# A change to a kernel

A Trainium2 kernel in raw Bass. Each change is traced through the code before it is run; then its result is given, and at the end why.

## The inputs

From the reference program:

~~~python
D_MODEL = 1024
BATCH = 1
SEQ = 1024
DEPTH = 1
DEC_BATCH = 8
DEC_SEQ = 1
PAST_LEN = 4096
PAGE_SIZE = 128
MLA_HEADS = 8
MLA_NOPE = 64
MLA_ROPE = 32
MLA_VDIM = 64
MLA_Q_RANK = 256
MLA_KV_RANK = 128
MLA_SCALE = (MLA_NOPE + MLA_ROPE) ** -0.5
ROPE_THETA = 10000.0
Q_BLOCK = 128
GLA_HEADS = 4
GLA_DK = 64
GLA_DV = 128
GLA_GATE_RANK = 16
GLA_TAU = 16.0
GLA_CHUNK = 64
MLA_WIDTH = MLA_HEADS * MLA_VDIM
GLA_WIDTH = GLA_HEADS * GLA_DV
MIX_WIDTH = MLA_WIDTH + GLA_WIDTH
IN_SPLITS = (MLA_Q_RANK, MLA_KV_RANK, MLA_ROPE, MLA_WIDTH, GLA_HEADS * GLA_DK, GLA_HEADS * GLA_DK, GLA_WIDTH, GLA_GATE_RANK, GLA_WIDTH)
IN_WIDTH = MLA_Q_RANK + MLA_KV_RANK + MLA_ROPE + MLA_WIDTH + 2 * GLA_HEADS * GLA_DK + GLA_WIDTH + GLA_GATE_RANK + GLA_WIDTH
DEEPNORM_ALPHA = (2 * DEPTH) ** 0.25
DEEPNORM_BETA = (8 * DEPTH) ** -0.25
NORM_EPS = 1e-6
kernel_name = "hybrid_mla_gla_deepnorm_adaln_step"
F32 = jnp.float32
~~~

The reference program's inputs, by name, type and shape:

~~~text
x_prompt: float32 [1, 1024, 1024]
x_sample: float32 [8, 1, 1024]
cache_kv_latent: float32 [1, 320, 128, 128]
cache_k_rope: float32 [1, 320, 128, 32]
state_gla: float32 [1, 8, 4, 64, 128]
page_table: int32 [8, 32]
c_prompt: float32 [1, 1024]
c_sample: float32 [8, 1024]
w_ada: float32 [1, 1024, 3072]
b_ada: float32 [1, 3072]
w_in: float32 [1, 1024, 2480]
q_norm_g: float32 [1, 256]
w_uq: float32 [1, 256, 768]
kv_norm_g: float32 [1, 128]
w_uk: float32 [1, 128, 8, 64]
w_uv: float32 [1, 128, 8, 64]
w_gate_up: float32 [1, 16, 256]
b_gate: float32 [1, 256]
gla_norm_g: float32 [1, 4, 128]
w_out: float32 [1, 1024, 1024]
ln_g: float32 [1, 1024]
ln_b: float32 [1, 1024]
~~~

## The kernel

This version passes the check below. Parts that the changes do not touch are left out, as marked.

~~~python
from contextlib import ExitStack
import numpy as np
import concourse.bass as bass
from concourse import mybir
F32 = mybir.dt.float32
F32R = mybir.dt.float32r
I32 = mybir.dt.int32
U8 = mybir.dt.uint8
ALU = mybir.AluOpType
ACT = mybir.ActivationFunctionType
AX_X = mybir.AxisListType.X
P = 128
D = 1024
SEQ = 1024
NB = 8
PAST, PAGE = 4096, 128
H, NOPE, ROPE, VD = 8, 64, 32, 64
QK = NOPE + ROPE
QR, KVR = 256, 128
GH, DK, DV, GR = 4, 64, 128, 16
W_CQ, W_CKV, W_KR, W_GM, W_GQ, W_GK, W_GV, W_GL, W_GG, W_END = (
# ... lines 22 to 24 left out
MLA_SCALE = float(QK) ** -0.5
GLA_SCALE = float(DK) ** -0.5
# ... lines 27 to 34 stand in the diff
SUBS = PAGE // ROWS
PAGES = P // SUBS
# ... lines 37 to 40 left out
CN = 8432
NEG = -1.0e30
LN_EXP_SET = 6
def shape_constants():
# ... lines 45 to 50 left out
    sums = np.zeros((P, LEVELS + 1, P), np.float32)
# ... lines 52 to 60 left out
    low = np.stack([m[32 * g:32 * g + 32, WIDE:, 32 * g:32 * g + 32] for g in range(4)]).reshape(P, -1)
# ... lines 62 to 68 left out
    c["rope"] = np.ascontiguousarray(
        t.reshape(T + 1, P, 2, ROPE).transpose(1, 0, 2, 3)).astype(np.float32)
    fold = np.zeros((P, 32), np.float32)
    for g in range(4):
        for b in range(NB):
# ... lines 74 to 84 stand in the diff
    c["own"] = own
    own8 = np.zeros((NB, NB), np.float32)
    own8[np.arange(NB), np.arange(NB)] = 1
# ... lines 88 to 90 left out
def hybrid_step(nc, a, o):
    with ExitStack() as ctx:
        def sb(name, shape, dt=F32):
            return ctx.enter_context(nc.sbuf_tensor("s_" + name, shape, dt))
        def sem(name):
            return ctx.enter_context(nc.semaphore(name))
        def in_turn(*uses):
            views = []
            for name, shape, dt in uses[:-1]:
# ... lines 100 to 109 stand in the diff
        KTh = kt_buf[0:QK, :].rearrange("p (h s) -> p h s", h=H)
        w_out = kt_buf[:].rearrange("p (k n) -> p k n", k=KT)
        mixT = act_buf
        ident = sb("ident", [P, P])
        after = sb("after", [P, P])
        future = sb("future", [P, P])
        N_PAIRS = (LEVELS - WIDE) * 32
# ... lines 117 to 119 left out
        rope = sb("rope", [P, T + 1, 2, ROPE])
        fold = sb("fold", [P, 32])
        own = sb("own", [P, NB, NB])
# ... lines 123 to 129 stand in the diff
        g_q = sb("g_q", [P, QR])
        g_kv = sb("g_kv", [P, KVR])
# ... lines 132 to 138 stand in the diff
        banks = ctx.enter_context(nc.psum_tensor("banks", [P, 8, 512], F32))
        taken = [0]
        def carve(n, *dims, rows=P, at=None, region=None):
            region = C if region is None else region
            start = taken[0] if at is None else at
            taken[0] = start + n
            v = region[0:rows, start:start + n]
            if len(dims) > 1:
                names = "abcd"[:len(dims)]
                v = v.rearrange(f"p ({' '.join(names)}) -> p {' '.join(names)}",
# ... lines 149 to 177 stand in the diff
        lnss = carve(2)
        rstd = carve(2)
# ... lines 180 to 198 left out
        S = carve(2 * DV, 2, DV)
        assert taken[0] <= CN, taken[0]
        act_flat = act_buf[:].rearrange("p k s -> p (k s)")
        taken[0] = 0
        sums = carve((LEVELS + 1) * P, region=act_flat)
# ... lines 204 to 206 left out
        taken[0] = 0
# ... lines 208 to 217 left out
        taken[0] = 0
# ... lines 219 to 239 left out
        taken[0] = LAST * LAT
# ... lines 241 to 244 left out
        taken[0] = 0
# ... lines 246 to 256 left out
        idx = ctx.enter_context(nc.sbuf_tensor("s_idx", [P, NSTEPS], I32))
        taken[0] = 0
        state = carve(NB * 2 * DV, NB, 2, DV, region=kt_buf)
        s_kz = carve(NB * 256, NB, 256, rows=NB, region=kt_buf)
        taken[0] = 0
        latT = [carve(4 * 512, 4, 512) for _ in range(2)]
        kroT = [carve(4 * P, 4, P) for _ in range(2)]
# ... lines 264 to 270 stand in the diff
        s_la = carve(256, rows=NB)
# ... lines 272 to 277 left out
        taken[0] = 0
        w_out_hi = carve(KT * D, KT, D, region=z_parts)
        m_hi, m_lo = ([carve(KT * P, KT, P, region=z_parts) for _ in range(2)] for _ in range(2))
        taken[0] = 0
# ... lines 282 to 292 left out
        assert taken[0] <= CN, taken[0]
# ... lines 294 to 301 stand in the diff
        chain_a = sem("chain_a")
        x_transposed = sem("x_transposed")
        x_copied = sem("x_copied")
        c_transposed = sem("c_transposed")
        ada_used = sem("ada_used")
        sproj_part = sem("sproj_part")
# ... lines 308 to 315 stand in the diff
        w_ready = sem("w_ready")
        proj_done = sem("proj_done")
        proj_copied = sem("proj_copied")
        sproj_done = sem("sproj_done")
        sproj_copied = sem("sproj_copied")
        silu_done = sem("silu_done")
# ... lines 322 to 355 left out
        sums_in = sem("sums_in")
# ... lines 357 to 441 left out
        def V(j, h):
            return z[:, j, W_GQ + VD * h:W_GQ + VD * h + VD]
        def gT(i):
# ... lines 445 to 450 stand in the diff
        def hold(eng):
            eng.sem_inc(held, 1)
        CONSTS = [
            (ident[:], a["c_ident"]), (after[:], a["c_after"]),
            (future[:], a["c_future"]), (pairs_f, a["c_pairs"]), (rope[:], a["c_rope"]),
# ... lines 456 to 462 stand in the diff
            (gain[:], a["gla_norm_g"].rearrange("h v -> v h")),
            (g_q[:], a["q_norm_g"].to_broadcast([P, QR])),
            (g_kv[:], a["kv_norm_g"].to_broadcast([P, KVR])),
# ... lines 466 to 511 stand in the diff
                sp.dma_start(o["kr_prompt"][0, 0, P * t:P * t + P, :], kr96[t % 2][:, NOPE:QK]).then_inc(kv_out[t % 2], 16)
                sp.wait_ge(a_copied, 3 * t + 3)
                sp.dma_start(KTh[NOPE:QK, 1:H, P * t:P * t + P],
                             KTh[NOPE:QK, 0:1, P * t:P * t + P].to_broadcast([ROPE, H - 1, P])).then_inc(kr_in, 16)
            sp.wait_ge(S_ready, 2 * T)
            st_p = o["st_prompt"][0, 0].rearrange("(hp par) d e -> par d hp e", par=2)
            for par in range(2):
                sp.dma_start(st_p[par], S[64 * par:64 * par + 64, :, :]).then_inc(S_out, 16)
# ... lines 520 to 547 left out
            with sp.Fori(0, T - 1, 1) as t:
# ... lines 549 to 551 left out
                sp.dma_start(o["y_prompt"][0, bass.ds(t * P, P), :], y_t).then_inc(y_out, 16)
# ... lines 553 to 557 left out
            for s_ in kv_out:
                sp.wait_ge(s_, 16 * T)
        @block.gpsimd
        def _(pool):
# ... lines 562 to 574 stand in the diff
                nc.gpsimd.memset(v, 0.0).then_inc(padded, 1)
            nc.gpsimd.memset(glT, 1.0).then_inc(padded, 1)
            nc.gpsimd.memset(S, 0.0).then_inc(padded, 1)
            nc.gpsimd.memset(attm, 0.0).then_inc(padded, 1)
# ... lines 579 to 595 left out
            def gather(n):
                at = bass.IndirectOffsetOnAxis(ap=idx[:, n:n + 1], axis=0)
# ... lines 598 to 614 left out
            def low_mixed(t, u):
                pool.wait_ge(h_hi_ready, t + (2 * KT + 1))
                hold(pool)
                nc.gpsimd.tensor_tensor(m_lo[u], mixT[:, :, bass.ds(t * P, P)], m_hi[u], ALU.subtract).then_inc(m_staged, 1)
            for t in range(2):
                low_mixed(t, t)
            with pool.Fori(1, T // 2, 1) as j:
                for u in range(2):
# ... lines 623 to 672 stand in the diff
            n_a = 0
            def rms(t):
                n0 = n_a
                nc.scalar.activation(junk[:, 0:QR], z[:, t, W_CQ:W_CKV], ACT.Square, accum_out=ss[:, 0:1]).then_inc(chain_a, 1)
                nc.scalar.activation(junk[:, QR:QR + KVR], z[:, t, W_CKV:W_KR], ACT.Square, accum_out=ss[:, 1:2]).then_inc(chain_a, 1)
                act.wait_ge(chain_a, n0 + 2)
                nc.scalar.activation(lnss[:, 0:1], ss[:, 0:1], ACT.Ln, bias=eps_t[:], scale=1.0 / QR).then_inc(chain_a, 1)
                nc.scalar.activation(lnss[:, 1:2], ss[:, 1:2], ACT.Ln, bias=eps_t[:], scale=1.0 / KVR).then_inc(chain_a, 1)
                act.wait_ge(chain_a, n0 + 4)
# ... lines 682 to 708 left out
            def soft(t):
                n0 = n_a
# ... lines 711 to 715 left out
            def decay(t, c):
                hp, half = c % 2, c // 2
# ... lines 718 to 739 left out
            def o_stats(t):
                n0 = n_a
# ... lines 742 to 797 left out
            for s in range(len(STEPS) + LAG):
                if s < len(STEPS):
# ... lines 800 to 807 left out
                    nc.scalar.activation(Pm[s % 3][:, 0:w], score_bank(s)[:, 0:w], ACT.Exp, bias=nmx[:, s % 4:s % 4 + 1],
                                         scale=MLA_SCALE, accum_out=rsum[:, s % 4:s % 4 + 1]).then_inc(p_ready, 1)
# ... lines 810 to 893 left out
            def deviation(t, rows):
                act.wait_ge(y_var, t + 1)
                nc.scalar.activation(lr[0:rows, 0:1], bag[0:rows, 1:2], ACT.Ln, bias=eps_t[0:rows], scale=1.0).then_inc(chain_a, 1)
                act.wait_ge(chain_a, t + (n_a + 11))
                nc.scalar.activation(lr[0:rows, 1:2], lr[0:rows, 0:1], ACT.Exp, scale=-0.5).then_inc(y_rstd, 1)
            deviation(0, NB)
            deviation(1, P)
            with act.Fori(0, T // 2 - 1, 1) as j:
                for u in range(2):
                    act.wait_ge(y_proj, j * 2 + (u + 3))
                    hold(act)
                    high_mixed(j * 2 + (u + 2), u)
                    deviation(j * 2 + (u + 2), P)
# ... lines 907 to 964 stand in the diff
            dve.wait_ge(padded, 8)
            dve.wait_ge(masks_ready, 1)
            def norm_rows(t):
                n0 = n_d
# ... lines 969 to 1053 left out
            for k in range(-2, T + 1):
# ... lines 1055 to 1058 left out
                if k + 2 < T:
                    n_d = gate_parts(k + 2)
                    n_d = norm_rows(k + 2)
# ... lines 1062 to 1223 left out
            nc.vector.tensor_tensor(selw, wt.unsqueeze(3).to_broadcast([P, NB, SPLITS, 32]),
                                    sel[:].unsqueeze(1).unsqueeze(1).to_broadcast([P, NB, SPLITS, 32]), ALU.mult).then_inc(f_dm, 1)
# ... lines 1226 to 1229 left out
            dve.wait_ge(chain_d, n_d)
# ... lines 1231 to 1233 left out
            nc.vector.tensor_copy(oT_lat, banks[:, 4, 0:256].rearrange("p (f x) -> p f x", f=2)).then_inc(f_dm, 1)
            dve.wait_ge(p_pe, PREP["v"])
# ... lines 1236 to 1242 stand in the diff
            def norm_out(t, rows, gate, bk):
                v = slice(0, rows)
                at = lambda c: t * 5 + (n_d + c)
# ... lines 1246 to 1249 left out
                nc.vector.scalar_tensor_tensor(out=r_t[v], in0=x_t[v], scalar=ALPHA, in1=r_t[v], op0=ALU.mult, op1=ALU.add).then_inc(chain_d, 1)
                dve.wait_ge(chain_d, at(1))
# ... lines 1252 to 1258 left out
                nc.vector.tensor_scalar(y_t[v], r_t[v], bag[v, 0:1], lr[v, 1:2], ALU.subtract, ALU.mult).then_inc(chain_d, 1)
                dve.wait_ge(chain_d, at(4))
                nc.vector.tensor_tensor(y_t[v], y_t[v], g_ln[v], ALU.mult).then_inc(chain_d, 1)
                dve.wait_ge(chain_d, at(5))
                nc.vector.tensor_tensor(y_t[v], y_t[v], b_ln[v], ALU.add).then_inc(y_ready, 1)
            norm_out(0, NB, gateS, 4)
            with dve.Fori(0, T // 2, 1) as j:
                for u in range(2):
                    norm_out(j * 2 + (u + 1), P, gateP, 2 * u)
# ... lines 1268 to 1348 stand in the diff
            pe.wait_ge(padded, 8)
            def latent_rows(t):
# ... lines 1351 to 1355 left out
                nc.tensor.transpose(banks[0:QK, 6, 384:512], kr96[t % 2], ident[:]).then_inc(a_transposed, 1)
# ... lines 1357 to 1380 left out
            def decays(t, c):
                hp, half = c % 2, c // 2
# ... lines 1383 to 1416 left out
            def far_products(t):
# ... lines 1418 to 1424 left out
                for hp in range(2):
                    for blk in range(2):
                        for par in range(2):
                            rows, c0, at = slice(64 * par, 64 * par + 64), P * hp + 64 * blk, 96 - 32 * blk
# ... lines 1429 to 1473 left out
            for k in range(-2, T + 1):
# ... lines 1475 to 1501 left out
                    gated_columns(k - 1)
# ... lines 1503 to 1508 stand in the diff
                hp = p % 4
# ... lines 1510 to 1721 left out
            last.then_inc(sproj_done, 1)
# ... lines 1723 to 1727 left out
            def project_out(t, u, first):
                pe.wait_ge(m_staged, t + 1)
                if not first:
# ... lines 1731 to 1737 stand in the diff
                        for n, (m_, w_) in enumerate(((m_hi, w_out_hi), (m_hi, w_out_lo), (m_lo, w_out_hi))):
                            last = nc.tensor.matmul(banks[:, 2 * u + q, :], m_[u][:, k, :], w_[:, k, 512 * q:512 * q + 512],
# ... lines 1740 to 1778 left out
~~~

## The check

Each version is built for the chip and then run in the instruction-level simulator with its race detector on. The run must end, and the outputs must be finite and agree with the reference within bounds. A version can fail by a data race, a semaphore race, a deadlock, NaN or inf, wrong values, a read of memory that it has not written, or a refusal by the build. The simulator fills memory that was never written with NaN and refuses most reads of bytes that still belong to an earlier tile. The race detector takes semaphore waits and drains, with what follows from them, as order. Queue order serves between TensorE's matmuls and transposes, except in the row-tile case below; on another engine it does not order a compute instruction's write after an earlier compute instruction's read, whatever the distance. It also counts as data races, when nothing orders them, two engines on one PSUM bank and 32-partition quadrant, reads included; two matmuls from different row tiles of one tiling mode into one bank and quadrant; and two Pool instructions in which different Q7 cores both read or both write the same 16 partitions, the cores being counted from each operand's start partition. A wait on an engine's compute instruction covers its earlier compute instructions. Most reads of SBUF or PSUM bytes last written under another tensor's name are refused, padding included.

## Change 1, to the kernel above

~~~diff
--- before.py
+++ after.py
@@ -27,8 +27,9 @@
 TAU = 16.0
 T = SEQ // P
 KT = D // P
-CH = 248
-NCH = W_END // CH
+EDGES = (0, 448, 956, 1462, W_GG, W_GG + 256, W_END)
+NCH = len(EDGES) - 1
+HALF = SEQ // 2
 LEVELS = 7
 WIDE = 2
 ROWS = 16
@@ -74,11 +75,12 @@
             fold[32 * g + b, b] = 1
     c["fold"] = fold
     c["sel"] = (r[:, None] % H == np.arange(32)[None, :] % H).astype(np.float32)
-    g1 = np.zeros((64, 2, P + 32), np.float32)
+    g1 = np.zeros((P, 2, P + 32), np.float32)
     for ch in range(2):
-        g1[32 * ch + NB, ch, :P] = 1
-        for b in range(NB):
-            g1[32 * ch + b, ch, P + b] = 1
+        for part in (0, 64):
+            g1[part + 32 * ch + NB, ch, :P] = 1
+            for b in range(NB):
+                g1[part + 32 * ch + b, ch, P + b] = 1
     c["pick"] = g1
     own = np.zeros((P, NB, NB), np.float32)
     own[:, np.arange(NB), np.arange(NB)] = 1
@@ -100,10 +102,13 @@
                 with nc.sbuf_tensor("s_" + name, shape, dt) as v:
                     views.append(v)
             return views + [sb(*uses[-1])]
-        z_parts, z = in_turn(("out_parts", [P, KT * D + 4 * KT * P], F32R), ("z", [P, T, W_END], F32))
-        x_buf, h_hi, w_out_lo, kt_buf = in_turn(("x", [P, KT * SEQ], F32), ("h_hi", [P, KT, SEQ], F32R),
-                                                ("w_out_lo", [P, KT, D], F32R), ("kt", [P, H * SEQ], F32))
-        hT, h_lo, act_buf = in_turn(("hT", [P, KT, SEQ], F32), ("h_lo", [P, KT, SEQ], F32R), ("mixT", [P, KT, SEQ], F32))
+        z_parts, z_r, z = in_turn(("out_parts", [P, KT * D + 4 * KT * P], F32R), ("z_r", [P, T, W_END], F32R),
+                                  ("z", [P, T, W_END], F32))
+        x_buf, h_b, w_out_lo, kt_buf = in_turn(("x", [P, KT * SEQ], F32), ("h_b", [P, 2, KT, HALF], F32R),
+                                               ("w_out_lo", [P, KT, D], F32R), ("kt", [P, H * SEQ], F32))
+        h_a, act_buf = in_turn(("h_a", [P, 2, KT, HALF], F32R), ("mixT", [P, KT, SEQ], F32))
+        h_hi = [h_a[:, 0], h_b[:, 0]]
+        h_lo = [h_a[:, 1], h_b[:, 1]]
         C_parts, C = in_turn(("w_parts", [P, CN], F32R), ("temps", [P, CN], F32))
         zs = sb("zs", [NB, W_END])
         x_all = x_buf[:].rearrange("p (t d) -> p t d", t=T)
@@ -123,7 +128,7 @@
         own8 = sb("own8", [NB, NB])
         sub = sb("sub", [P, 1])
         sel = sb("sel", [P, 32])
-        w_uq = sb("w_uq", [P, 2, H * QK])
+        F, w_uq = in_turn(("front", [P, 2 * H * QK], F32), ("w_uq", [P, 2, H * QK], F32))
         w_uk = sb("w_uk", [P, H * NOPE])
         w_uv = sb("w_uv", [P, H * VD])
         w_gu = sb("w_gu", [GR + 1, GH * DK])
@@ -132,7 +137,7 @@
         b_gt = sb("b_gt", [P, GH * DK])
         g_gla = sb("g_gla", [P, GH * DV])
         gain = sb("gain", [P, GH])
-        modB = sb("modB", [64, 512])
+        modB = sb("modB", [P, 512])
         hsT = sb("hsT", [P, KT, 32])
         eps_t = sb("eps_t", [P, 1])
         mixTs = hsT
@@ -149,29 +154,36 @@
                                 **{k: d for k, d in zip(names, dims)})
             return v
         z_flat = z[:].rearrange("p t n -> p (t n)")
-        NADA = 6
-        ada_ring = [z_flat[:, i * 3 * D:(i + 1) * 3 * D] for i in range(NADA)]
+        ada_ring = [z_flat[:, 2 * D * k:2 * D * k + 2 * D] for k in range(KT)]
+        ada_gate = z[:, :, W_END - D:W_END]
+        H0, L0 = EDGES[1], EDGES[1] + HALF
+        taken[0] = KT * 2 * D
+        c_in = carve(D, rows=9, region=z_flat)
+        modA = carve(512, region=z_flat)
         taken[0] = 0
-        c_in = carve(D, rows=9)
-        c_act = carve(D, rows=9)
-        cT = carve(KT * 32, KT, 32)
-        x_s = carve(D, rows=NB)
-        xsT = carve(KT * NB, KT, NB)
-        b_adaA = carve(512)
-        b_adaB = carve(512)
-        modA = carve(512)
-        shT = carve(KT)
-        scT = carve(KT)
-        shsT = carve(KT * NB, KT, NB)
-        scsT = carve(KT * NB, KT, NB)
-        hs_tmp = carve(KT * NB, KT, NB)
-        pairs_f = carve(N_PAIRS)
-        assert taken[0] <= CN
-        assert taken[0] <= CN - KT * CH
-        w_hi = [carve(KT * CH, KT, CH, at=i * KT * CH, region=C_parts) for i in (0, 2)]
-        w_raw, w_lo = ([carve(KT * CH, KT, CH, at=i, region=reg) for i in (CN - KT * CH, KT * CH)]
-                       for reg in (C, C_parts))
-        zs_part = carve(CH, at=6100)
+        zs_part = carve(512, region=F)
+        cT = carve(KT * 32, KT, 32, region=F)
+        xsT = carve(KT * NB, KT, NB, region=F)
+        shT = carve(KT, region=F)
+        scT = carve(KT, region=F)
+        shsT = carve(KT * NB, KT, NB, region=F)
+        scsT = carve(KT * NB, KT, NB, region=F)
+        hs_tmp = carve(KT * NB, KT, NB, region=F)
+        pairs_f = carve(N_PAIRS, region=F)
+        assert taken[0] <= 2 * H * QK
+        h_raw = [z[:, k, H0:L0] for k in range(KT)]
+        x_s = z[0:NB, T - 1, L0 + EDGES[1]:L0 + EDGES[1] + D]
+        assert taken[0] <= 2 * H * QK and KT * 2 * D + D + 512 <= (T - 1) * W_END + L0
+        def in_C(at, c, parts):
+            w = EDGES[c + 1] - EDGES[c]
+            return carve(KT * w, KT, w, at=at, region=C_parts if parts else C)
+        n4 = KT * (EDGES[5] - EDGES[4])
+        A, B = 0, CN - 2 * n4
+        w_hi = [in_C(A, 0, True), z_r[:, :, EDGES[4]:EDGES[4] + EDGES[2] - EDGES[1]], z_r[:, :, EDGES[3]:EDGES[3] + EDGES[3] - EDGES[2]],
+                z_r[:, :, EDGES[4]:EDGES[4] + EDGES[4] - EDGES[3]], in_C(A, 4, True), in_C(B, 5, True)]
+        w_raw, w_lo = ([in_C(B, 0, parts), in_C(B, 1, parts), in_C(A, 2, parts), in_C(B, 3, parts),
+                        in_C(A + n4, 4, parts), in_C(B + n4, 5, parts)] for parts in (False, True))
+        w_lo[0] = z_r[:, :, L0:L0 + EDGES[1]]
         taken[0] = 0
         junk = carve(512)
         ss = carve(2)
@@ -264,7 +276,7 @@
         sq4 = carve(H * 4 * ROPE, H, 4, ROPE, rows=NB)
         s_junk = carve(512, rows=NB)
         s_gl = s_junk
-        pick = carve(2 * (P + 32), 2, P + 32, rows=64)
+        pick = carve(2 * (P + 32), 2, P + 32)
         s_zg = carve(256, rows=NB)
         s_zn = carve(256, rows=NB)
         s_zm = carve(256, rows=NB)
@@ -294,8 +306,11 @@
         const_in = sem("const_in")
         held = sem("held")
         x_in = [sem(f"x_in{i}") for i in range(2)]
-        ada_in = [sem(f"ada_in{i}") for i in range(6)]
-        w_in_in = [sem(f"w_in_in{i}") for i in range(2)]
+        ada_in = [sem(f"ada_in{i}") for i in range(KT)]
+        gate_in = sem("gate_in")
+        gate_used = sem("gate_used")
+        uq_in = sem("uq_in")
+        w_in_in = [sem(f"w_in_in{i}") for i in range(NCH)]
         padded = sem("padded")
         masks_ready = sem("masks_ready")
         chain_d = sem("chain_d")
@@ -308,8 +323,9 @@
         mod_ready = sem("mod_ready")
         modT_done = sem("modT_done")
         hs_ready = sem("hs_ready")
-        hf_ready = sem("hf_ready")
-        hf2_ready = sem("hf2_ready")
+        modT_ready = sem("modT_ready")
+        evac_a = sem("evac_a")
+        evac_d = sem("evac_d")
         h_hi_ready = sem("h_hi_ready")
         h_ready = sem("h_ready")
         w_hi_ready = sem("w_hi_ready")
@@ -445,6 +461,15 @@
             return z[:, i, W_GM:W_GQ].rearrange("p (h s) -> p h s", h=4)
         def score_bank(s):
             return banks[:, 2 * (s % 2):2 * (s % 2) + 2, :].rearrange("p b n -> p (b n)")
+        BY_DVE = (0, 3, 6)
+        BY_ACT = tuple(k for k in range(KT) if k not in BY_DVE)
+        def x_bank(half, k):
+            return (k if k < 7 else 1) if half == 0 else 2 + k % 6
+        def w_parts_ready(c, k):
+            return k + 1 if c == 0 else KT + 2 * (c - 1) + k // 4 + 1
+        def brought(eng, half, k):
+            mine, signal = (BY_DVE, evac_d) if k in BY_DVE else (BY_ACT, evac_a)
+            eng.wait_ge(signal, half * len(mine) + mine.index(k) + 1)
         lat_rows = a["cache_kv_latent"].rearrange("n (s r) d -> (n s) (r d)", r=ROWS)
         kro_rows = a["cache_k_rope"].rearrange("n (s r) d -> (n s) (r d)", r=ROWS)
         block = ctx.enter_context(nc.Block())
@@ -456,7 +481,6 @@
             (near[:], a["c_near"]),
             (own[:], a["c_own"]), (own8[:], a["c_own8"]), (sub[:], a["c_sub"]),
             (sel[:], a["c_sel"]),
-            (w_uq[:], a["w_uq"].rearrange("(k p) n -> p k n", p=P)),
             (w_uk[:], a["w_uk"].rearrange("r h n -> r (h n)")),
             (w_uv[:], a["w_uv"].rearrange("r h n -> r (h n)")),
             (w_gu[0:GR, :], a["w_gate_up"]), (w_gu[GR:GR + 1, :], a["b_gate"]),
@@ -466,46 +490,51 @@
             (b_gt[:], a["b_gate"].to_broadcast([P, GH * DK])),
             (g_gla[:], a["gla_norm_g"].rearrange("h v -> (h v)").unsqueeze(0).to_broadcast([P, GH * DV])),
         ]
-        EARLY = [(fold[:], a["c_fold"]), (c_in[0:NB, :], a["c_sample"]), (c_in[NB:NB + 1, :], a["c_prompt"]),
-                 (x_s[:], a["x_sample"])]
+        EARLY = [(c_in[0:NB, :], a["c_sample"]), (c_in[NB:NB + 1, :], a["c_prompt"]),
+                 (x_s[:], a["x_sample"]), (fold[:], a["c_fold"])]
         for g in range(4):
-            EARLY.append((b_adaA[32 * g:32 * g + 32, :], a["b_ada"][:, 512 * g:512 * g + 512].to_broadcast([32, 512])))
+            EARLY.append((modA[32 * g:32 * g + 32, :], a["b_ada"][:, 512 * g:512 * g + 512].to_broadcast([32, 512])))
         for g in range(2):
-            EARLY.append((b_adaB[32 * g:32 * g + 32, :],
+            EARLY.append((modB[32 * g:32 * g + 32, :],
                           a["b_ada"][:, 2048 + 512 * g:2560 + 512 * g].to_broadcast([32, 512])))
         early_in = sem("early_in")
         ident_in = sem("ident_in")
         N_EARLY, N_CONST = 16 * len(EARLY), 16 * (len(CONSTS) - 1)
-        w_ada = a["w_ada"].rearrange("(k p) n -> k p n", p=P)
+        w_ada = a["w_ada"].rearrange("(k p) n -> p k n", p=P)
         w_in = a["w_in"].rearrange("(k p) n -> p k n", p=P)
         x_p = a["x_prompt"].rearrange("(t p) d -> p t d", p=P)
         @block.sync
         def _(sp):
             for s_ in FROM_ONE:
                 sp.sem_inc(s_, 1)
-            sp.dma_start(CONSTS[0][0], CONSTS[0][1]).then_inc(ident_in, 16)
-            for dst, src in EARLY:
-                sp.dma_start(dst, src).then_inc(early_in, 16)
+            def columns_in(c):
+                sp.dma_start(w_raw[c], w_in[:, :, EDGES[c]:EDGES[c + 1]]).then_inc(w_in_in[c], 16)
+            columns_in(0)
+            for k in range(KT):
+                sp.dma_start(ada_ring[k], w_ada[:, k, 0:2 * D]).then_inc(ada_in[k], 16)
             for half in range(2):
                 for t in range(half * 4, half * 4 + 4):
                     sp.dma_start(x_all[:, t, :], x_p[:, t, :]).then_inc(x_in[half], 16)
-            for k in range(KT):
-                if k >= NADA:
-                    sp.wait_ge(ada_used, k - NADA + 1)
-                sp.dma_start(ada_ring[k % NADA], w_ada[k]).then_inc(ada_in[k % NADA], 16)
-            for c in range(NCH):
-                if c == 1:
-                    sp.wait_ge(h_ready, 2 * KT)
-                    sp.wait_ge(masks_ready, 1)
-                if c >= 2:
-                    sp.wait_ge(proj_done, 8 * (c - 1))
-                sp.dma_start(w_raw[c % 2], w_in[:, :, CH * c:CH * c + CH]).then_inc(w_in_in[c % 2], 16)
-                if c == 0:
-                    with nc.allow_non_contiguous_dma(reason="gains by column"):
-                        for dst, src in CONSTS[1:]:
-                            sp.dma_start(dst, src).then_inc(const_in, 16)
+            sp.wait_ge(modT_done, 1)
+            sp.dma_start(ada_gate, w_ada[:, :, 2 * D:3 * D]).then_inc(gate_in, 16)
+            with nc.allow_non_contiguous_dma(reason="gains by column"):
+                for dst, src in CONSTS[1:]:
+                    sp.dma_start(dst, src).then_inc(const_in, 16)
+            sp.wait_ge(sproj_done, 1)
+            columns_in(1)
+            sp.wait_ge(proj_done, 8)
+            columns_in(2)
+            sp.wait_ge(proj_done, 16)
+            columns_in(3)
+            sp.wait_ge(proj_done, 24)
+            columns_in(4)
+            sp.wait_ge(proj_done, 32)
+            columns_in(5)
+            sp.wait_ge(proj_done, 8 * (NCH - 1) + T // 2)
+            sp.dma_start(sums, a["c_sums"]).then_inc(sums_in, 16)
             sp.wait_ge(proj_done, 8 * NCH)
-            sp.dma_start(sums, a["c_sums"]).then_inc(sums_in, 16)
+            sp.wait_ge(masks_ready, 1)
+            sp.dma_start(w_uq[:], a["w_uq"].rearrange("(k p) n -> p k n", p=P)).then_inc(uq_in, 16)
             for t in range(T):
                 sp.wait_ge(normed, t + 1)
                 sp.dma_start(o["kv_prompt"][0, 0, P * t:P * t + P, :], ckvn[t % 2]).then_inc(kv_out[t % 2], 16)
@@ -562,13 +591,9 @@
             nc.gpsimd.memset(cT, 0.0).then_inc(padded, 1)
             nc.gpsimd.memset(hsT[:], 0.0).then_inc(padded, 1)
             nc.gpsimd.memset(eps_t[:], EPS).then_inc(padded, 1)
-            pool.wait_ge(hs_ready, 1)
-            for k in range(KT):
-                nc.gpsimd.tensor_scalar(hT[:, k, 512:], hT[:, k, 512:], scT[:, k:k + 1], shT[:, k:k + 1],
-                                        ALU.mult, ALU.add).then_inc(hf2_ready, 1)
             pool.wait_ge(const_in, N_CONST)
             nc.gpsimd.tensor_copy(masks[:], pairs_f).then_inc(masks_ready, 1)
-            pool.wait_ge(silu_done, 5)
+            pool.wait_ge(silu_done, 3)
             pool.wait_ge(proj_copied, T * NCH)
             pool.wait_ge(sproj_copied, NCH)
             for v in kr96:
@@ -623,50 +648,71 @@
                     low_mixed(j * 2 + u, u)
         @block.scalar
         def _(act):
+            act.dma_start(CONSTS[0][0], CONSTS[0][1]).then_inc(ident_in, 16)
+            for dst, src in EARLY:
+                act.dma_start(dst, src).then_inc(early_in, 16)
             act.wait_ge(early_in, N_EARLY)
-            nc.scalar.activation(c_act, c_in, ACT.Silu).then_inc(silu_done, 1)
-            def split_w(slot):
-                nc.scalar.activation(w_hi[slot], w_raw[slot], ACT.Copy).then_inc(w_hi_ready, 1)
-            act.wait_ge(c_transposed, 1)
-            act.wait_ge(w_in_in[0], 16)
+            nc.scalar.activation(c_in, c_in, ACT.Silu).then_inc(silu_done, 1)
+            def split_w(c):
+                act.wait_ge(w_in_in[c], 16)
+                for j in range(0, KT, 4):
+                    nc.scalar.activation(w_hi[c][:, j:j + 4, :], w_raw[c][:, j:j + 4, :], ACT.Copy).then_inc(w_hi_ready, 1)
             split_w(0)
-            for n in range(2 * KT):
-                k, half = n % KT, slice(512 * (n // KT), 512 * (n // KT) + 512)
-                if n < KT:
-                    act.wait_ge(hf_ready, n + 1)
-                else:
-                    act.wait_ge(hf2_ready, n - KT + 1)
-                nc.scalar.activation(h_hi[:, k, half], hT[:, k, half], ACT.Copy).then_inc(h_hi_ready, 1)
-            def copy_chunk(c, slot, arrived, func=ACT.Copy):
+            def bring(half, k):
+                act.wait_ge(x_transposed, 2 + KT * half + k)
+                if half == 1:
+                    act.wait_ge(h_ready, k + 1)
+                nc.scalar.activation(h_raw[k], banks[:, x_bank(half, k), :], ACT.Identity, bias=shT[:, k:k + 1],
+                                     scale=scT[:, k:k + 1]).then_inc(evac_a, 1)
+            def high(half, k):
+                brought(act, half, k)
+                nc.scalar.activation(h_hi[half][:, k, :], h_raw[k], ACT.Copy).then_inc(h_hi_ready, 1)
+            act.wait_ge(modT_ready, 2)
+            for half in range(2):
+                bring(half, 1)
+                high(half, 0)
+                bring(half, 2)
+                high(half, 1)
+                high(half, 2)
+                bring(half, 4)
+                high(half, 3)
+                bring(half, 5)
+                high(half, 4)
+                bring(half, 7)
+                for k in range(5, KT):
+                    high(half, k)
+            def copy_samples(c):
+                act.wait_ge(sproj_done, 2 * c + 2)
+                nc.scalar.activation(zs[:, EDGES[c]:EDGES[c + 1]], banks[0:NB, 7, 0:EDGES[c + 1] - EDGES[c]],
+                                     ACT.Silu if c >= NCH - 2 else ACT.Copy).then_inc(sproj_copied, 1)
+            def copy_chunk(c, func=ACT.Copy):
+                n = EDGES[c + 1] - EDGES[c]
                 for t in range(T):
                     act.wait_ge(proj_done, 8 * c + t + 1)
-                    hold(act)
-                    nc.scalar.activation(z[:, t, bass.ds(c * CH, CH)], banks[:, t % 6, 0:CH], func).then_inc(proj_copied, 1)
-                    if t == 2:
-                        act.wait_ge(sproj_done, 2 * c + 2)
-                        hold(act)
-                        nc.scalar.activation(zs[:, bass.ds(c * CH, CH)], banks[0:NB, 7, 0:CH], func).then_inc(sproj_copied, 1)
-                        if arrived is not None:
-                            act.wait_ge(w_in_in[1 - slot], arrived)
-                            split_w(1 - slot)
+                    nc.scalar.activation(z[:, t, EDGES[c]:EDGES[c + 1]], banks[:, t % 6, 0:n], func).then_inc(proj_copied, 1)
+                    if c + 1 < NCH and t == (3 if c == 0 else 2):
+                        split_w(c + 1)
+                    if c == 0 and t == 5:
+                        copy_samples(0)
+                    if c == 1 and t == 0:
+                        copy_samples(1)
+                    if 1 <= c < NCH - 1 and t == 5:
+                        copy_samples(c + 1)
             def silu(c0, c1, chunks):
                 act.wait_ge(proj_copied, T * chunks)
                 act.wait_ge(sproj_copied, chunks)
                 nc.scalar.activation(z[:, :, c0:c1], z[:, :, c0:c1], ACT.Silu).then_inc(silu_done, 1)
                 nc.scalar.activation(zs[:, c0:c1], zs[:, c0:c1], ACT.Silu).then_inc(silu_done, 1)
-            assert NCH % 2 == 0 and (NCH - 2) * CH >= W_GG > (NCH - 3) * CH >= W_GQ
-            copy_chunk(0, 0, 16)
-            with act.Fori(0, (NCH - 4) // 2, 1) as i:
-                for u in range(2):
-                    copy_chunk(i * 2 + (u + 1), 1 - u, i * 16 + 32)
-            silu(W_GM, W_GQ, NCH - 3)
-            for c in range(NCH - 3, NCH):
-                copy_chunk(c, c % 2, 16 * ((c + 1) // 2 + 1) if c + 1 < NCH else None,
-                           ACT.Silu if c >= NCH - 2 else ACT.Copy)
-            silu(W_GG, (NCH - 2) * CH, NCH - 2)
+            assert EDGES[2] >= W_GQ and W_GG == EDGES[4]
+            for c in range(3):
+                copy_chunk(c)
+            silu(W_GM, W_GQ, 3)
+            copy_chunk(3)
+            copy_chunk(4, ACT.Silu)
+            copy_chunk(5, ACT.Silu)
             act.wait_ge(proj_copied, T * NCH)
             act.wait_ge(sproj_copied, NCH)
-            act.wait_ge(silu_done, 5)
+            act.wait_ge(silu_done, 3)
             act.wait_ge(padded, 3)
             act.add_instruction(mybir.InstLoadActFuncSet(name=nc.get_next_instruction_name(), act_func_set_id=LN_EXP_SET,
                                                          ins=[], outs=[]))
@@ -907,58 +953,72 @@
             deviation(T, P)
         @block.vector
         def _(dve):
-            for n in range(2 * KT):
-                k, half = n // 2, n % 2
-                dve.wait_ge(x_transposed, n + 1)
-                nc.vector.tensor_copy(hT[:, k, 512 * half:512 * half + 512], banks[:, n % 4, :]).then_inc(x_copied, 1)
-            dve.wait_ge(x_transposed, 2 * KT + 1)
+            dve.wait_ge(x_transposed, 1)
             nc.vector.tensor_copy(xsT, banks[:, 4, 0:KT * NB].rearrange("p (k b) -> p k b", k=KT)).then_inc(x_copied, 1)
             dve.wait_ge(c_transposed, 1)
             dve.wait_ge(padded, 1)
             nc.vector.tensor_copy(cT[:, :, 0:9], banks[:, 5, 0:KT * 9].rearrange("p (k b) -> p k b", k=KT)).then_inc(x_copied, 1)
+            def low_w(c):
+                for j in range(2):
+                    dve.wait_ge(w_hi_ready, 2 * c + j + 1)
+                    part = slice(4 * j, 4 * j + 4)
+                    nc.vector.tensor_tensor(w_lo[c][:, part, :], w_raw[c][:, part, :], w_hi[c][:, part, :], ALU.subtract).then_inc(w_ready, 1)
+            for k in range(KT):
+                dve.wait_ge(w_hi_ready, k // 4 + 1)
+                dve.wait_ge(ada_used, min(KT, (k * W_END + L0 + EDGES[1] - 1) // (2 * D) + 1))
+                nc.vector.tensor_tensor(w_lo[0][:, k, :], w_raw[0][:, k, :], w_hi[0][:, k, :], ALU.subtract).then_inc(w_ready, 1)
             dve.wait_ge(ada_used, KT)
-            nc.vector.tensor_tensor(modA, banks[:, 6, :], b_adaA, ALU.add).then_inc(mod_ready, 1)
-            nc.vector.tensor_tensor(modB[:], banks[0:64, 7, :], b_adaB[0:64, :], ALU.add).then_inc(mod_ready, 1)
+            dve.wait_ge(early_in, N_EARLY)
+            nc.vector.tensor_tensor(modA, banks[:, 6, :], modA, ALU.add).then_inc(mod_ready, 1)
             dve.wait_ge(modT_done, 1)
-            mt = banks[:, 0, :].rearrange("p (s g r) -> p s g r", s=4, g=4)
+            mt = banks[:, 7, :].rearrange("p (s g r) -> p s g r", s=4, g=4)
             kv = lambda t_: t_.rearrange("p (g s) -> p g s", g=2)
-            nc.vector.tensor_copy(kv(shT), mt[:, :, 0:2, NB].rearrange("p s g -> p g s")).then_inc(chain_d, 1)
-            nc.vector.tensor_scalar(kv(scT), mt[:, :, 2:4, NB].rearrange("p s g -> p g s"), 1.0, None, ALU.add).then_inc(chain_d, 1)
-            for g in range(2):
-                nc.vector.tensor_copy(shsT[:, 4 * g:4 * g + 4, :], mt[:, :, g, 0:NB]).then_inc(chain_d, 1)
-                nc.vector.tensor_scalar(scsT[:, 4 * g:4 * g + 4, :], mt[:, :, 2 + g, 0:NB], 1.0, None, ALU.add).then_inc(chain_d, 1)
-            dve.wait_ge(chain_d, 6)
-            dve.wait_ge(x_copied, 2 * KT + 1)
-            nc.vector.tensor_tensor(hs_tmp, xsT, scsT, ALU.mult).then_inc(chain_d, 1)
-            dve.wait_ge(chain_d, 7)
-            dve.wait_ge(padded, 2)
-            nc.vector.tensor_tensor(hsT[:, :, 0:NB], hs_tmp, shsT, ALU.add).then_inc(hs_ready, 1)
-            def low_parts(n):
-                k, half = n % KT, slice(512 * (n // KT), 512 * (n // KT) + 512)
-                dve.wait_ge(h_hi_ready, n + 1)
-                if n >= KT:
-                    dve.wait_ge(hf2_ready, n - KT + 1)
-                nc.vector.tensor_tensor(h_lo[:, k, half], hT[:, k, half], h_hi[:, k, half], ALU.subtract).then_inc(h_ready, 1)
-            def fold_chunk(c, slot):
+            nc.vector.tensor_copy(kv(shT), mt[:, :, 0:2, NB].rearrange("p s g -> p g s")).then_inc(modT_ready, 1)
+            nc.vector.tensor_scalar(kv(scT), mt[:, :, 2:4, NB].rearrange("p s g -> p g s"), 1.0, None, ALU.add).then_inc(modT_ready, 1)
+            dve.wait_ge(modT_ready, 2)
+            def bring(half, k):
+                dve.wait_ge(x_transposed, 2 + KT * half + k)
+                if half == 1:
+                    dve.wait_ge(h_ready, k + 1)
+                    dve.wait_ge(h_hi_ready, k + 1)
+                nc.vector.tensor_scalar(h_raw[k], banks[:, x_bank(half, k), :], scT[:, k:k + 1], shT[:, k:k + 1],
+                                        ALU.mult, ALU.add).then_inc(evac_d, 1)
+            def low(half, k):
+                dve.wait_ge(h_hi_ready, KT * half + k + 1)
+                if half == 1:
+                    dve.wait_ge(x_transposed, 1 + 2 * KT)
+                nc.vector.tensor_tensor(h_lo[half][:, k, :], h_raw[k], h_hi[half][:, k, :], ALU.subtract).then_inc(h_ready, 1)
+            for half in range(2):
+                bring(half, 0)
+                if half == 0:
+                    for g in range(2):
+                        nc.vector.tensor_copy(shsT[:, 4 * g:4 * g + 4, :], mt[:, :, g, 0:NB]).then_inc(chain_d, 1)
+                        nc.vector.tensor_scalar(scsT[:, 4 * g:4 * g + 4, :], mt[:, :, 2 + g, 0:NB], 1.0, None, ALU.add).then_inc(chain_d, 1)
+                low(half, 0)
+                bring(half, 3)
+                low(half, 1)
+                low(half, 2)
+                bring(half, 6)
+                for k in range(3, KT):
+                    low(half, k)
+                if half == 0:
+                    dve.wait_ge(chain_d, 4)
+                    dve.wait_ge(x_copied, 1)
+                    nc.vector.tensor_tensor(hs_tmp, xsT, scsT, ALU.mult).then_inc(chain_d, 1)
+                    dve.wait_ge(chain_d, 5)
+                    dve.wait_ge(padded, 2)
+                    nc.vector.tensor_tensor(hsT[:, :, 0:NB], hs_tmp, shsT, ALU.add).then_inc(hs_ready, 1)
+            dve.wait_ge(gate_used, 1)
+            nc.vector.tensor_tensor(modB[0:64], banks[0:64, 7, :], modB[0:64], ALU.add).then_inc(mod_ready, 1)
+            nc.vector.tensor_copy(modB[64:P], banks[64:P, 7, :]).then_inc(mod_ready, 1)
+            for c in range(NCH):
+                n = EDGES[c + 1] - EDGES[c]
                 dve.wait_ge(sproj_done, 2 * c + 1)
-                nc.vector.tensor_copy(zs_part, banks[:, 6, 0:CH]).then_inc(sproj_part, 1)
-                dve.wait_ge(w_hi_ready, c + 1)
-                nc.vector.tensor_tensor(w_lo[slot], w_raw[slot], w_hi[slot], ALU.subtract).then_inc(w_ready, 1)
-            for n in range(KT):
-                nc.vector.tensor_scalar(hT[:, n, 0:512], hT[:, n, 0:512], scT[:, n:n + 1], shT[:, n:n + 1],
-                                        ALU.mult, ALU.add).then_inc(hf_ready, 1)
-                if n > 1:
-                    low_parts(n - 2)
-                if n == 4:
-                    fold_chunk(0, 0)
-            for n in range(KT - 2, 2 * KT):
-                low_parts(n)
-            with dve.Fori(0, (NCH - 2) // 2, 1) as i:
-                for u in range(2):
-                    fold_chunk(i * 2 + (u + 1), 1 - u)
-            fold_chunk(NCH - 1, 1)
-            n_d = 7
-            dve.wait_ge(silu_done, 5)
+                nc.vector.tensor_copy(zs_part[:, 0:n], banks[:, 6, 0:n]).then_inc(sproj_part, 1)
+                if c > 0:
+                    low_w(c)
+            n_d = 5
+            dve.wait_ge(silu_done, 3)
             dve.wait_ge(proj_copied, T * NCH)
             dve.wait_ge(sproj_copied, NCH)
             dve.wait_ge(const_in, N_CONST)
@@ -1236,7 +1296,7 @@
             nc.vector.tensor_tensor(mixTs[:, 0:4, 0:NB], banks[:, 1, 0:32].rearrange("p (k b) -> p k b", k=4), s_gmT, ALU.mult).then_inc(f_mix, 1)
             dve.wait_ge(sproj_done, 2 * NCH + 1)
             for k in range(KT):
-                dve.wait_ge(w_hi_ready, NCH + k + 1)
+                dve.wait_ge(w_hi_ready, 2 * NCH + k + 1)
                 nc.vector.tensor_tensor(w_out_lo[:, k, :], w_out[:, k, :], w_out_hi[:, k, :], ALU.subtract).then_inc(w_ready, 1)
             dve.wait_ge(ln_in, 32)
             dve.wait_ge(gate_bc, 5)
@@ -1268,81 +1328,109 @@
         @block.tensor
         def _(pe):
             pe.wait_ge(ident_in, 16)
-            for n in range(2 * KT):
-                k, half = n // 2, n % 2
-                if n < 2:
-                    pe.wait_ge(x_in[half], 64)
-                if n >= 4:
-                    pe.wait_ge(x_copied, n - 3)
-                for t in range(4):
-                    last = nc.tensor.transpose(banks[:, n % 4, P * t:P * t + P],
-                                               x_all[:, 4 * half + t, P * k:P * k + P], ident[:])
-                last.then_inc(x_transposed, 1)
             pe.wait_ge(early_in, N_EARLY)
             for k in range(KT):
                 last = nc.tensor.transpose(banks[:, 4, NB * k:NB * k + NB], x_s[:, P * k:P * k + P], ident[0:NB, 0:NB])
             last.then_inc(x_transposed, 1)
             pe.wait_ge(silu_done, 1)
             for k in range(KT):
-                last = nc.tensor.transpose(banks[:, 5, 9 * k:9 * k + 9], c_act[:, P * k:P * k + P], ident[0:9, 0:9])
+                last = nc.tensor.transpose(banks[:, 5, 9 * k:9 * k + 9], c_in[:, P * k:P * k + P], ident[0:9, 0:9])
             last.then_inc(c_transposed, 1)
-            pe.wait_ge(x_copied, 2 * KT + 2)
+            pe.wait_ge(x_copied, 2)
             for k in range(KT):
-                pe.wait_ge(ada_in[k % NADA], 16 * (k // NADA + 1))
-                for ch in range(6):
-                    g = ch % 4
-                    last = nc.tensor.matmul(banks[32 * g:32 * g + 32, 6 + ch // 4, :], cT[:, k, :],
-                                            ada_ring[k % NADA][:, 512 * ch:512 * ch + 512],
+                pe.wait_ge(ada_in[k], 16)
+                for ch in range(4):
+                    last = nc.tensor.matmul(banks[32 * ch:32 * ch + 32, 6, :], cT[:, k, :], ada_ring[k][:, 512 * ch:512 * ch + 512],
                                             start=(k == 0), stop=(k == KT - 1))
                 last.then_inc(ada_used, 1)
-            pe.wait_ge(mod_ready, 2)
+            pe.wait_ge(mod_ready, 1)
             for s_ in range(4):
-                last = nc.tensor.transpose(banks[:, 0, P * s_:P * s_ + P], modA[:, P * s_:P * s_ + P], ident[:])
+                last = nc.tensor.transpose(banks[:, 7, P * s_:P * s_ + P], modA[:, P * s_:P * s_ + P], ident[:])
             last.then_inc(modT_done, 1)
-            def samples_part(slot):
+            def rows_transposed(half, k):
+                if (half, k) == (0, 7):
+                    brought(pe, 0, 1)
+                if half == 1 and k >= 6:
+                    brought(pe, 1, k - 6)
+                for t in range(4):
+                    last = nc.tensor.transpose(banks[:, x_bank(half, k), P * t:P * t + P],
+                                               x_all[:, 4 * half + t, P * k:P * k + P], ident[:])
+                last.then_inc(x_transposed, 1)
+            def gate_columns():
+                pe.wait_ge(gate_in, 16)
+                brought(pe, 1, 5)
+                for kk in range(4):
+                    for par in range(2):
+                        for ch in range(2):
+                            g = 2 * par + ch
+                            last = nc.tensor.matmul(banks[32 * g:32 * g + 32, 7, :], cT[:, 2 * kk + par, :],
+                                                    ada_gate[:, 2 * kk + par, 512 * ch:512 * ch + 512], start=(kk == 0), stop=(kk == 3))
+                last.then_inc(gate_used, 1)
+            def samples_part(c):
+                if c == 0:
+                    pe.wait_ge(hs_ready, 1)
+                    brought(pe, 1, 4)
+                else:
+                    pe.wait_ge(w_in_in[c], 16)
+                    pe.wait_ge(sproj_part, c)
                 for kk in range(2):
                     for g in range(4):
-                        last = nc.tensor.matmul(banks[32 * g:32 * g + 32, 6, 0:CH], hsT[:, 4 * kk + g, :],
-                                                w_raw[slot][:, 4 * kk + g, :], start=(kk == 0), stop=(kk == 1))
+                        last = nc.tensor.matmul(banks[32 * g:32 * g + 32, 6, 0:EDGES[c + 1] - EDGES[c]], hsT[:, 4 * kk + g, :],
+                                                w_raw[c][:, 4 * kk + g, :], start=(kk == 0), stop=(kk == 1))
                 last.then_inc(sproj_done, 1)
-            def chunk(c, slot, peeled, arrived):
-                pe.wait_ge(w_ready, c + 1)
+            def samples_fold(c):
+                pe.wait_ge(sproj_part, c + 1)
+                if c == 0:
+                    pe.wait_ge(mod_ready, 3)
+                else:
+                    pe.wait_ge(sproj_copied, c)
+                n = EDGES[c + 1] - EDGES[c]
+                nc.tensor.matmul(banks[0:32, 7, 0:n], fold[:], zs_part[:, 0:n], start=True, stop=True).then_inc(sproj_done, 1)
+            def rows_projected(c, t):
+                half, n0 = t // 4, P * (t % 4)
+                if c == 0:
+                    if t in (2, 3):
+                        brought(pe, 1, t + 4)
+                    if t == 4:
+                        pe.wait_ge(h_ready, 2 * KT)
+                    if t >= 6:
+                        pe.wait_ge(proj_copied, t - 5)
+                elif t < 2:
+                    pe.wait_ge(proj_copied, 8 * c + t - 1)
+                elif t < 6:
+                    pe.wait_ge(proj_copied, 8 * c + t - 7)
+                else:
+                    pe.wait_ge(proj_copied, 8 * c + t - 5)
+                for k in range(KT):
+                    if t == 0:
+                        pe.wait_ge(w_ready, w_parts_ready(c, k))
+                    if c == 0 and t == 0:
+                        pe.wait_ge(h_ready, k + 1)
+                    for n, (h_, w_) in enumerate(((h_hi, w_hi), (h_hi, w_lo), (h_lo, w_hi))):
+                        last = nc.tensor.matmul(banks[:, t % 6, 0:EDGES[c + 1] - EDGES[c]], h_[half][:, k, n0:n0 + P], w_[c][:, k, :],
+                                                start=(k == 0 and n == 0), stop=(k == KT - 1 and n == 2))
+                last.then_inc(proj_done, 1)
+            pe.wait_ge(x_in[0], 64)
+            for k in range(KT):
+                rows_transposed(0, k)
+            for c in range(NCH):
                 for t in range(T):
-                    if peeled and t == T // 2:
-                        pe.wait_ge(h_ready, 2 * KT)
-                    if peeled:
-                        if t >= 6:
-                            pe.wait_ge(proj_copied, t - 5)
-                    elif t < 2:
-                        pe.wait_ge(proj_copied, 8 * c + t - 1)
-                    elif t < 6:
-                        pe.wait_ge(proj_copied, 8 * c + t - 7)
-                    else:
-                        pe.wait_ge(proj_copied, 8 * c + t - 5)
-                    for k in range(KT):
-                        if peeled and t == 0:
-                            pe.wait_ge(h_ready, k + 1)
-                        for n, (h_, w_) in enumerate(((h_hi, w_hi), (h_hi, w_lo), (h_lo, w_hi))):
-                            last = nc.tensor.matmul(banks[:, t % 6, 0:CH], h_[:, k, P * t:P * t + P],
-                                                    w_[slot][:, k, :], start=(k == 0 and n == 0),
-                                                    stop=(k == KT - 1 and n == 2))
-                    last.then_inc(proj_done, 1)
-                    if t == 0:
-                        pe.wait_ge(sproj_part, c + 1)
-                        if not peeled:
-                            pe.wait_ge(sproj_copied, c)
-                        nc.tensor.matmul(banks[0:32, 7, 0:CH], fold[:], zs_part, start=True, stop=True).then_inc(sproj_done, 1)
-                    if t == 2 and arrived is not None:
-                        pe.wait_ge(w_in_in[1 - slot], arrived)
-                        samples_part(1 - slot)
-            pe.wait_ge(hs_ready, 1)
-            pe.wait_ge(w_in_in[0], 16)
-            samples_part(0)
-            chunk(0, 0, True, 16)
-            with pe.Fori(0, (NCH - 2) // 2, 1) as i:
-                for u in range(2):
-                    chunk(i * 2 + (u + 1), 1 - u, False, i * 16 + 32)
-            chunk(NCH - 1, 1, False, None)
+                    rows_projected(c, t)
+                    if c == 0 and t == 0:
+                        pe.wait_ge(x_in[1], 64)
+                        pe.wait_ge(hs_ready, 1)
+                        for k in range(KT):
+                            rows_transposed(1, k)
+                    if c == 0 and t == 2:
+                        gate_columns()
+                    if c == 0 and t == 3:
+                        samples_part(0)
+                    if c == 0 and t == 4:
+                        samples_fold(0)
+                    if c + 1 < NCH and t == (5 if c == 0 else 2):
+                        samples_part(c + 1)
+                    if c + 1 < NCH and t == (7 if c == 0 else 4):
+                        samples_fold(c + 1)
             pe.wait_ge(proj_copied, T * NCH)
             pe.wait_ge(sproj_copied, NCH)
             pe.wait_ge(const_in, N_CONST)
@@ -1503,6 +1591,7 @@
                 if 0 <= k + 1 < T:
                     latent_values(k + 1)
             pe.wait_ge(e_ready, 5 * T)
+            pe.wait_ge(uq_in, 16)
             q_proj(0, 0)
             def products(p):
                 i = STEPS[2 * p][0]
@@ -1731,7 +1820,7 @@
                     pe.wait_ge(y_read, t + 1)
                 for k in range(KT):
                     if first and t == 0:
-                        pe.wait_ge(w_ready, NCH + k + 1)
+                        pe.wait_ge(w_ready, w_parts_ready(NCH - 1, KT - 1) + k + 1)
                         if k == KT // 2:
                             samples_sum()
                     for q in range(2):
~~~

### Trace

1. The diff in order.
 - Constants: `EDGES` replaces ten 248-wide chunks with six of widths 448, 508, 506, 506, 256, 256; `pick` gets 128 rows.
 - Allocation: `z_r` and `front` become further names over z and w_uq; `h_a` and `h_b` hold the high and low parts per half; modB gets 128 rows.
 - Carving: ada ring, `c_in`, `modA`, `h_raw`, `x_s` move into z; small items move into F; `w_hi/w_raw/w_lo` get a slot per chunk.
 - Semaphores: `gate_in`, `gate_used`, `uq_in`, `modT_ready`, `evac_a`, `evac_d`, per-chunk `w_in_in`; `hf_ready`, `hf2_ready` go.
 - SP and ACT queues: new DMA order, later `w_uq`, earlier `sums`.
 - Pool loses its hT pass. ACT and DVE share the PSUM evacuation. PE is unrolled, with `gate_columns` on bank 7.
 - Later waits move to `2 * NCH` and `w_parts_ready`.

2. Does the z packing overlap anything live? W_END = 2480, H0 = 448, L0 = 960. The ring takes flat 0..16384, `c_in` 16384..17408, `modA` 17408..17920. `h_raw[7]` is 17808..18320, so it overlaps modA by 112 columns. h_raw is written after `wait_ge(modT_ready, 2)`, which follows `modT_done`, the last read of modA. `w_lo[0][:,7]` is 18320..18768 and `x_s` starts at 18768; they only touch.

3. `w_lo[0][:,k]` is written while the ring is in use. k=0: columns 960..1408, wait `ada_used` 1. k=3: 8400..8848, wait 8847//2048+1 = 5. k=6: 15840..16288, wait 8. k=7 lies past the ring. Each wait covers the ring slot beneath it.

4. `ada_gate` is columns 1456..2480 of each row, over the ring, `c_in` and `x_s`. SP waits `modT_done`, after all their PE reads. Next over it is `w_hi[1]` (1968..2476), written by ACT at c=0, t=3 after `proj_done` 4. PE issues `gate_columns()` after t=2 and before t=3; by the Trainium skill (TensorE) matmuls complete in program order, so the gate reads are over.

5. Weights in C: A = 0, B = 8432 - 4096 = 4336. `w_raw[1]` ends at 8400, `w_raw[2]` at 4048, `w_raw[5]` at 8432. `w_raw[1]` lands on `w_raw[0]` after `sproj_done` 1, by which time PE has met `w_ready` 8 at t=0, so DVE and ACT are finished too. Chunks 2, 3, 4, 5 wait `proj_done` 8, 16, 24, 32, each retiring the chunk whose slot is taken.

6. For c>0 `w_lo[c]` replaces `w_raw[c]` in place, under C_parts. Could PE still be reading w_raw for the samples? DVE waits `sproj_done, 2 * c + 1` first: 3 for c=1, which is `samples_part(1)`. ACT's read of each half precedes `w_hi_ready` 2c+j+1. Input and output are elementwise the same addresses, and each k block is read under C before it becomes C_parts.

7. Outputs against w_hi in z: chunk 1 writes 448..956 after `proj_done` 9, beyond PE's `h_ready` 16 wait. Chunk 2 writes 956..1462 over the dead `w_lo[0]`. Chunk 3 writes 1462..1968 over `w_hi[2]` after `proj_done` 25. Chunk 4 writes 1968..2224 over `w_hi[3]` after 33. All 2480 columns end up written under z before later stages read them.

8. Banks while rows are brought in. Half 0: k=0..6 in banks 0..6, k=7 in bank 1 after `brought(pe, 0, 1)`. Banks 4, 5 were emptied by `x_copied` 2, bank 6 by `mod_ready` 1. Half 1: banks 2..7, then 2 and 3 again after `brought(pe, 1, 0)` and `(1, 1)`. Bank 7 held `mt`: PE waits `hs_ready`, and DVE reaches it only after `chain_d` 4, past all mt reads. Projections t=2, 3 wait `brought` 6, 7; t=4, 5 wait `h_ready` 16; gate waits k=5, samples k=4; fold 0 waits `mod_ready` 3.

9. Can the two evacuators deadlock? DVE: bring 0, low 0, bring 3, low 1, low 2, bring 6. ACT: bring 1, high 0, bring 2, high 1, high 2, bring 4, high 3. high 0 needs `evac_d` 1; low 0 needs `h_hi_ready` 1; high 3 needs `evac_d` 2, issued after low 0. No cycle there. In half 1, low 0 needs `x_transposed` 17; PE's last transposes need `evac_d` 4 and `evac_a` 6, both issued ahead of that wait.

10. Rewriting `h_raw[k]` in half 1: ACT waits `h_ready` k+1, and that DVE instruction waited for ACT's own high read, so even same-engine write-after-read is covered. DVE waits both signals. `h_hi[1]` lies on x rows t 0..3, read by half 0 transposes (`x_transposed` already 11). `h_lo[1]` lies on t 4..7 and waits 17.

11. Chunk pipeline. c=0: part 0 after t=3, fold 0 after t=4, part 1 after t=5, fold 1 after t=7. Fold 1 waits `sproj_part` 2 and `sproj_copied` 1; ACT copies sample 0 at t=5 after `proj_done` 6. c=1: ACT copies sample 1 at t=0 (`sproj_done` 4), sample 2 at t=5 (6). A middle bank reuse, c=3 t=0: wait `proj_copied` 23, which is c=2 t=6 in bank 0. Last: samples 5 copied at c=4 t=5, six in all. `silu_done` totals 1 + 2 = 3, matching the three waits. `w_ready` totals 8 + 10 = 18, the offset used for w_out; `w_hi_ready` totals 12 = 2 * NCH. `chain_d` is 4 + 1 = 5 = `n_d`.

12. F: 512+256+64+16+128+64+160 = 1200 of 1536. `w_uq` overwrites it after `proj_done` 48 and `masks_ready`; fold 5 is issued in c=4, and the mask copy is the remaining Pool reader. PE waits `uq_in` before `q_proj`. `sums` over h_a waits `proj_done` 44, when chunk 5 has finished t=0..3, the last h_a users.

13. modB: quadrant 32*(2*par+ch) matches `pick` at part + 32*ch for part 0 and 64. Rows 64..127 get a plain copy, so the bias counts once. The product reading modB and pick is left out; a whole-tensor operand sums both halves.

14. Operand legality: ACT Identity with [P,1] scale and bias from PSUM, and DVE ops with one PSUM tensor input, are allowed. Each matmul output is at most 508 fp32, within one bank. Partition bytes barely change.

15. No printed line leaves an access open. The riskiest is `w_hi[1]` over `ada_gate`, closed by `proj_done` 4, with in-place w_lo next, closed by `sproj_done` 2c+1. What remains are the left-out modB and w_uq readers. The forecast is a pass.

Verdict before the run: it passes the check (chance of passing: 82 in 100).

### Result

The version passed the check. It also gave the right result on a Trainium2 chip.

## Why change 1 passed

A near version failed with a data race:

~~~text
RaceCondition: Single-core race (core 0)
WRITE(s_w_uq) without proper synchronization with prior op READ(s_front) which is Pool instruction #8, but this WRITE is only synchronized with Pool instructions through #6. The current op is SDMA packets on HWDGE queue of SP (qSPDynamicHW) engines 0,1,2,3,4,5,6,7,8,9,10,11,12,13,14,15 (#42 on engine 0).
Prior Instruction I-225 :  PL TensorCopy wait:S[const_in]>=288 out=[dt.uint8@s_pairs_set:[[160, 128], [1, 160]]] in=[dt.float32@s_front_set+1040:[[1536, 128], [1, 160]]]  update:S[masks_ready]++1
[cut]
~~~

From that version to this one:

~~~diff
--- before.py
+++ after.py
@@ -534,4 +534,5 @@
             sp.dma_start(sums, a["c_sums"]).then_inc(sums_in, 16)
             sp.wait_ge(proj_done, 8 * NCH)
+            sp.wait_ge(masks_ready, 1)
             sp.dma_start(w_uq[:], a["w_uq"].rearrange("(k p) n -> p k n", p=P)).then_inc(uq_in, 16)
             for t in range(T):
~~~

`F, w_uq = in_turn(...)` puts the small early items and `w_uq` on the same bytes. The item read last outside the projection chain is `pairs_f`, at 512+256+64+8+8+64+64+64 = 1040, 160 wide. Pool reads it in `nc.gpsimd.tensor_copy(masks[:], pairs_f).then_inc(masks_ready, 1)`, after `const_in` only.

SP's `sp.wait_ge(proj_done, 8 * NCH)` retires the PE work, but no printed wait in the projection chain asks for `masks_ready`. The added `sp.wait_ge(masks_ready, 1)` is what orders the `w_uq` DMA after that copy. The near version differs in this one line. Its message names the pair: the write of `s_w_uq` by an SDMA packet on the SP queue against Pool instruction #8, the TensorCopy I-225 reading `s_front_set+1040`, with Pool covered only through #6.

The rule comes from the message and the check: two accesses by different engines to the same bytes, one of them a write, need a wait or an explicit drain, or what follows from them, between them. The earlier kernel had its own `masks_ready` wait before the chunk 1 load, after which ACT wrote `w_hi[1]` (3968..5952 of C) over `pairs_f` (5136..5296); this change removes that loop, so the wait had to reappear at the new overwriter.

The trace in hindsight. The forecast was right. Step 12 decided it: `w_uq` goes in "after `proj_done` 48 and masks_ready", with the mask copy as the remaining Pool reader, which is the near version's pair; its sum of 1200 recounts. Step 15 nevertheless ranked `w_hi[1]` over `ada_gate` as riskiest.

Step 14 is false in "Each matmul output is at most 508 fp32": the `w_ada` matmuls, gate ones included, write 512 columns, exactly one 2 KiB bank, so its conclusion stands. Step 1 is false in saying that the ada ring moves into z: the old `ada_ring` was already cut from `z_flat`, and the change only recuts it; nothing later rests on this.

Step 13 rested on the left-out modB and `pick` product, and step 15 kept the modB and `w_uq` readers open; the pass settles both for this check, and the right chip result agrees.

To carry over. When a change moves a buffer under a new overlapping name and removes the loop that held its old wait, list every engine that still reads the old bytes and check that the new overwriter waits for each, as with Pool's `masks_ready` copy here.
